# A change to a kernel

A Trainium2 kernel in raw Bass. Each change is traced through the code before it is run; then its result is given, and at the end why.

## The inputs

From the reference program:

~~~python
D_MODEL = 1024
BATCH = 1
SEQ = 256
DEPTH = 1
D_MIX = D_MODEL
NSA_HEADS = 8
NSA_KV_GROUPS = 2
NSA_HEAD_DIM = 64
NSA_HPG = NSA_HEADS // NSA_KV_GROUPS
CMP_BLOCK = 32
CMP_STRIDE = 16
CMP_HIDDEN = 256
SLC_BLOCK = 64
SLC_TOPK = 8
WINDOW = 512
FORCE_SCORE = 1e4
GLA_HEADS = 4
GLA_DK = 64
GLA_DV = 128
GLA_GATE_RANK = 16
GLA_TAU = 16.0
GLA_CHUNK = 64
ROPE_THETA = 500000.0
ROT_DIM = NSA_HEAD_DIM // 4
D_FF = 2816
CONV_W = 3
EPS = 1e-6
Q_BLOCK = 64
NEG = -1e30
NSA_Q_W = NSA_HEADS * NSA_HEAD_DIM
NSA_KV_W = NSA_KV_GROUPS * NSA_HEAD_DIM
GLA_QK_W = GLA_HEADS * GLA_DK
GLA_V_W = GLA_HEADS * GLA_DV
IN_SPLITS = [NSA_Q_W, 6 * NSA_KV_W, 3 * NSA_HEADS, GLA_QK_W, GLA_QK_W, GLA_V_W, GLA_GATE_RANK, GLA_V_W]
D_IN = sum(IN_SPLITS)
GRID_W = 64
D_CONV = 1024
CONV_WIDTH = 3
N_HEADS = 8
N_KV_HEADS = 2
HEAD_DIM = 128
AXIS_DIM = HEAD_DIM // 2
ROPE_THETA_2 = 10000.0
Q_BLOCK_2 = 128
D_Q = N_HEADS * HEAD_DIM
D_KV = N_KV_HEADS * HEAD_DIM
N_GROUPS = 8
EXPERTS_PER_GROUP = 8
def setup_inputs(seed=0):
    out = dict(first_inputs(seed))
    for name, value in second_inputs(seed + 1).items():
        if name != "x":
            out[name + "_2"] = value
    return out
def setup_inputs(seed=0):
    import zlib
    import numpy as np
    out = dict(_drawn_inputs(seed))
    spreads = {}
    factors = {'nsa_q_norm': 3.837,
     'nsa_k_norm': 4.188,
     'cmp_pos_k': 5.382,
     'norm1_g_2': 2.675,
     'q_norm_g_2': 8.0,
     'k_norm_g_2': 8.0,
     'norm2_g_2': 3.097}
    for name, (base, spread) in spreads.items():
        noise = np.random.default_rng([zlib.crc32(name.encode()), seed]).standard_normal(out[name].shape)
        drawn = base * np.exp(spread * noise) if base else spread * noise
        out[name] = __import__('jax').numpy.asarray(drawn.astype(out[name].dtype))
    for name, factor in factors.items():
        out[name] = (out[name] * factor).astype(out[name].dtype)
    return out
~~~

## The kernel

This version passes the check below. Parts that the changes do not touch are left out, as marked.

~~~python
from contextlib import ExitStack
import numpy as np
import concourse.bass as bass
from concourse import mybir
F32 = mybir.dt.float32
I32 = mybir.dt.int32
U32 = mybir.dt.uint32
ALU = mybir.AluOpType
ACT = mybir.ActivationFunctionType
AX = mybir.AxisListType
P = 128
S = 256
D = 1024
KC = D // P
EPS = 1e-6
NEG = -1e30
QH, HD, G = 8, 64, 2
# ... lines 18 to 20 left out
TAU = 16.0
# ... lines 22 to 28 left out
NE, NG, EPG, DE = 64, 8, 8, 512
CAP = 32
ROUNDS = S // CAP
PAIRS = NE // 2
UNITS_PAIR = 6
# ... lines 34 to 77 left out
UNITS = ["cmp_in", "kv_tok", "q_tok", "gqk", "cmp1k", "cmp1v", "gv", "gout", "wout0", "wout1"]
U_FFN = len(UNITS)
# ... lines 80 to 84 left out
UNIT = {n: i for i, n in enumerate(UNITS)}
RING = 4
RING_SLOT = ([_u % RING for _u in range(U_FFN)] + [2 + _k % 2 for _k in range(FCH // 2)] + [0, 1, 3]
# ... lines 88 to 96 left out
PROD = {n: i for i, (n, _) in enumerate(PRODUCTS)}
BANKS = [(2 * (_i % 2), 2 * (_i % 2) + 1) for _i in range(len(PRODUCTS))]
# ... lines 99 to 126 left out
def two_blocks(nc, t, out):
    with ExitStack() as ctx:
        def sb(name, shape, dt=F32):
            return ctx.enter_context(nc.sbuf_tensor(name, shape, dt))
        def sem(name):
            return ctx.enter_context(nc.semaphore(name))
        ps = ctx.enter_context(nc.psum_tensor("ps", [P, 8, 512], F32))
        arena = sb("arena", [P, 11, 4096])
        h = sb("h", [P, 2, D])
        hT = sb("hT", [P, KC, S])
        consts = sb("consts", [P, N_KEPT])
        gcol = sb("gcol", [P, 4, KC])
        router_w = sb("router_w", [P, KC, NG + NE])
        wgate2 = sb("wgate2", [P, S])
        ssq = sb("ssq", [P, 2, 2])
        msq = sb("msq", [P, 2])
        rms = sb("rms", [P, 2])
        rstd = sb("rstd", [P, 2])
        tail = sb("tail", [P, 64])
        moe_hid = sb("moe_hid", [P, DE])
# ... lines 147 to 153 stand in the diff
        def by_pairs(z):
            return z.rearrange("p (j g d) -> p g j d", g=G, j=4)
        def gla_index(head, half):
            return (head % 2) * 4 + (head // 2) * 2 + half
        flat0 = arena[:, 0:3, :].rearrange("p a b -> p (a b)")
        flat1 = arena[:, 6:9, :].rearrange("p a b -> p (a b)")
        def carve(flat):
            at = [0]
            def take(*shape):
                n = int(np.prod(shape))
                v = flat[:, at[0]:at[0] + n]
                at[0] += n
                assert at[0] <= flat.shape[1]
                if len(shape) == 2:
                    v = v.rearrange("p (a b) -> p a b", a=shape[0])
                elif len(shape) == 3:
# ... lines 170 to 240 left out
        cbz, o2T = b1(KC, S), b1(KC, S)
# ... lines 242 to 244 left out
        mrg = xn2.rearrange("p a b -> p (a b)").rearrange("p (c s) -> p c s", c=KC)
        def down_at(i):
            place = ((arena[:, 6, :], arena[:, 7, :], flat1[:, 10240:12288], dense_slot("downA"), dense_slot("downB"),
                      dense_slot("downC"))[(0, 0, 1, 1, 2, 3, 3, 4, 4, 5, 5)[i]])
            at = (0, 1, 0, 1, 0, 0, 1, 0, 1, 0, 1)[i] * 2048
            return place[:, at:at + 2048].rearrange("p (a n) -> p a n", a=2)
        x_sums7 = [x_sum_0, z_s.rearrange("p a (b s) -> p (a b) s", s=P).rearrange("p (i c) s -> p i c s", i=2)]
        w_sum_a = xn2.rearrange("p a b -> p (a b)").rearrange("p (c n) -> p c n", c=4)
        r1_, r2_, r3_, r4_ = moe_turned[:, 0, :], moe_turned[:, 1, :], moe_hid[:], moe_y[:]
        m_tok = flat1[:, 0:2 * D].rearrange("p (a n) -> p a n", a=2)
        g_tok = cbz.rearrange("p a b -> p (a b)").rearrange("p (a n) -> p a n", a=2)
        def bank7(g, product):
            return ps[:, 4 * (g % 2) + BANK7[product], :]
        def dense_slot(name):
# ... lines 259 to 267 stand in the diff
        m1 = carve(moe_turned.rearrange("p a b -> p (a b)"))
        lg = m1(2, NG + NE)
        g8, e8 = m1(2, 8), m1(2, 8)
# ... lines 271 to 278 left out
        selw = wgate2[:].rearrange("p (a k s) -> p a k s", a=2, k=2)
        def w_sum(i, j):
            last_up = dense_slot(f"up{NPAIR - 1}")
# ... lines 282 to 288 stand in the diff
                return ps[:, ((5, 6), (7, 2))[half][c // 4] if k == 1 else 4 + 2 * half + c // 4, (c % 4) * P:(c % 4 + 1) * P]
            bank = c // 2
            return ps[:, bank, (c % 2) * S + half * P:(c % 2) * S + (half + 1) * P]
# ... lines 292 to 294 left out
        dense_used = sem("dense_used")
        moe_loaded = [sem(f"moe_loaded{i}") for i in range(NSLOT)]
# ... lines 297 to 342 left out
        acc_ready, sel_ready, selw_ready = sem("acc_ready"), sem("sel_ready"), sem("selw_ready")
        gathered, xg_ready = sem("gathered"), sem("xg_ready")
        up_half, down_half = sem("up_half"), sem("down_half")
        up_filled, silu_ready, hid_ready, hid_turned, aT_ready = (sem(n) for n in (
# ... lines 347 to 353 stand in the diff
            return t[w][:, c0:c0 + n].rearrange("(p c) n -> p c n", c=KC)
        def w_nat_view(w, c0, n):
            return t[w][:, c0:c0 + n].rearrange("(c p) n -> p c n", p=P)
        w_down = t["w_down"].rearrange("(a p) n -> p a n", p=P)
        def unit_loads(name, slot):
            full = dense_at(slot).rearrange("p (c n) -> p c n", c=KC)
            if name[:2] == "up":
                k = int(name[2:])
                up = dense_at(slot).rearrange("p (c g n) -> p c g n", c=KC, g=2)
                return [(up[:, :, g, :], w_in_view("w_up", g * FF + k * 256, 256)) for g in range(2)]
            if name[:4] == "down":
                a = {"downA": 10, "downB": 14, "downC": 18}[name]
                return [(dense_at(slot).rearrange("p (a n) -> p a n", a=4), w_down[:, a:a + 4, :])]
# ... lines 367 to 392 left out
        def _(sp):
            for half in range(2):
                sp.dma_start(h_res[:, half, :], t["x"][half * P:(half + 1) * P, :]).then_inc(x_in, 16)
            def released(u):
                return u + 1
            def static_units(lo, hi):
                for u in range(lo, hi):
                    if slot_before(u) is not None:
                        sp.wait_ge(dense_used, released(slot_before(u)))
                    for dst, src in unit_loads(UNITS[u], RING_SLOT[u]):
                        sp.dma_start(dst, src).then_inc(dense_loaded[RING_SLOT[u]], 16)
            sp.dma_start(consts[:, 0:P], t["consts"][:, 0:P]).then_inc(ident_in, 16)
            static_units(0, 1)
            sp.dma_start(consts[:, P:N_KEPT], t["consts"][:, P:N_KEPT]).then_inc(consts_in, 16)
            sp.dma_start(consts_rest, t["consts"][:, N_KEPT:N_CONST]).then_inc(consts_in, 16)
            static_units(1, U_FFN + 3)
            sp.wait_ge(hT_dve, 12)
            sp.wait_ge(hT_act, 12)
            sp.dma_start(arena[:, 6, :].rearrange("p (a n) -> p a n", a=4), w_down[:, 0:4, :]).then_inc(down_loaded, 16)
            static_units(U_FFN + 3, U_FFN + 4)
            sp.dma_start(arena[:, 7, :].rearrange("p (a n) -> p a n", a=4), w_down[:, 4:8, :]).then_inc(down_loaded, 16)
            static_units(U_FFN + 4, U_FFN + 5)
            sp.dma_start(down_at(4), w_down[:, 8:10, :]).then_inc(down_loaded, 16)
            static_units(U_FFN + 5, U_FFN + 6)
            static_units(UNIT["downA"], UNIT["downB"])
            static_units(U_FFN + 6, U_FFN + 7)
            static_units(UNIT["downB"], UNIT["downC"])
            static_units(U_FFN + 7, UNIT["downA"])
            static_units(UNIT["downC"], len(UNITS))
            def load_half(slot, pair, k):
                lo = (0, 0, 2048, 2048, 0, 2048)[k]
                src = t[("w1", "w3", "w1", "w3", "w2", "w2")[k]][2 * pair:2 * pair + 2, :, lo:lo + 2048]
                return sp.dma_start(MOE_SLOTS[slot].rearrange("p (e n) -> p e n", e=2), src.rearrange("e p n -> p e n"))
# ... lines 426 to 454 stand in the diff
            with nc.sync.If(fullest > CAP):
                with nc.sync.Fori(0, (ROUNDS - 1) * PAIRS) as i:
                    g = i % PAIRS
                    sp.wait_ge(y_filled, i + PAIRS)
                    for k in range(UNITS_PAIR):
                        load_whole(k, k, bass.ds(g * 2 + k % 2, 1)).then_inc(over_loaded, 16)
            for half in range(2):
                for n, done in ((0, out_dve), (1, out_act)):
                    sp.wait_ge(done, half + 1)
                    sp.dma_start(out[half * P:(half + 1) * P, n * 512:(n + 1) * 512], h[:, half, n * 512:(n + 1) * 512]
                                 ).then_inc(out_done, 16)
            sp.wait_ge(out_done, 64)
        @block.gpsimd
        def _(pool):
# ... lines 469 to 471 left out
            for i, n in enumerate(("attn_norm", "ffn_norm", "norm1_g_2", "norm2_g_2")):
                pool.dma_start(gcol[:, i, :], t[n].rearrange("o (p c) -> p (o c)", c=KC)).then_inc(gcol_in, 16)
# ... lines 474 to 490 left out
            pool.dma_start(router_w[:, :, 0:NG], t["w_group_2"].rearrange("(c p) n -> p c n", p=P)).then_inc(late_in, 16)
            pool.dma_start(router_w[:, :, NG:], t["w_router_2"].rearrange("(c p) n -> p c n", p=P)).then_inc(late_in, 16)
            for half in range(2):
                for n in range(2):
                    pool.wait_ge(bank_emptied_dve, emptied("D", PROD[f"wo_h{half}"], n))
                    nc.gpsimd.tensor_copy(
                        h[:, half, :].rearrange("p (c n) -> p n c", c=KC)[:, n * 64:(n + 1) * 64, :],
                        h_res[:, half, n * 512:(n + 1) * 512].rearrange("p (n c) -> p n c", c=KC)).then_inc(h_moved, 1)
        GCOL_IN, ROWS_IN, SMALL_IN, GAINS_IN, LATE_IN = 16 * 4, 16 * 9, 16 * 3, 16 * 2, 16 * 4
        @block.tensor
        def _(pe):
# ... lines 502 to 515 left out
            def wait_bank(step, bank):
                prior = earlier(step)
                if prior is not None:
                    eng = PRODUCTS[prior][1][bank]
                    pe.wait_ge(emptied_sem[eng], emptied(eng, prior, bank))
            unreleased = []
            def release_last():
                while unreleased:
                    pe.wait_ge(bank_filled, filled(unreleased.pop(0), 1))
                    pe.sem_inc(dense_used, 1)
            def part(name, xT, rows, q):
                u, step = UNIT[name], PROD[name]
# ... lines 528 to 531 left out
                at = BANKS[step][bank]
                if q % 2 == 0:
                    wait_bank(step, bank)
# ... lines 535 to 563 left out
            for c in range(KC):
                r0 = 64 * (c % 2)
                last = mm(ps[r0:r0 + 40, 1, 0:S], w[:, c, 256:296], hT[:, c, :], start=(c < 2), stop=(c >= KC - 2),
                          skip_group_check=True)
            last.then_inc(bank_filled, 1)
            pe.wait_ge(bank_filled, filled(0, 1))
            pe.sem_inc(dense_used, 1)
# ... lines 571 to 617 left out
            pe.sem_inc(dense_used, 2)
# ... lines 619 to 637 left out
            def out_of1(k):
# ... lines 639 to 643 left out
                at = (j % 2) * S
                for kb in range(2):
                    for g in range(G):
                        r, vcol = slice(HD * g, HD * g + HD), br * 256 + P + g * HD
                        last = mm(ps[r, 2, at + kb * P:at + S], zkv[:, kb, vcol:vcol + HD],
                                  pT[:, k % 2, g, kb * S:kb * P + S], start=(br == 0 and kb == 0), stop=False,
                                  skip_group_check=True)
                if br == 1:
                    r = slice(64 * (j % 2), 64 * (j % 2) + 64)
                    last = mm(ps[:, 2, at:at + S], vblk[r, :], pcT[r, j // 2, :], start=False, stop=True,
                              skip_group_check=True)
# ... lines 655 to 662 left out
            def gla_ds(odd):
                r0 = L * odd
                for hh in range(GH):
                    for half in range(2 - odd):
                        col = (hh // 2 * 2 + half) * P
                        last = mm(ps[GDK * (hh % 2):GDK * (hh % 2) + GDK, 3, col:col + P],
                                  khat[r0:r0 + L, half, hh * GDK:(hh + 1) * GDK],
                                  gv[r0:r0 + L, half, hh * GDV:(hh + 1) * GDV], start=True, stop=True,
                                  skip_group_check=True)
                last.then_inc(ds_filled, 1)
            def gla_out(e):
                r0 = GDK * e
                for n in range(4):
# ... lines 676 to 679 left out
                    for c in (2 * half, 2 * half + 1):
# ... lines 681 to 683 left out
                        last = mm(ps[t0:t0 + L, 3, col:col + P], qt[r0:r0 + GDK, hh // 2, c * L:(c + 1) * L],
                                  state[r0:r0 + GDK, hh // 2, c - 1, :], start=False, stop=(c % 2 == 1),
                                  skip_group_check=True)
# ... lines 687 to 691 left out
            def wout(half, n, gla, between=None):
                w = slot_view(UNIT[f"wout{n}"])
                at = BANKS[PROD[f"wout_h{half}"]][n]
                for c in (4, 5, 6, 7) if gla else (0, 2, 1, 3):
                    x = oT_gla[:, c - 4, :] if gla else oT_nsa[:, c, :]
                    last = mm(ps[:, at, :], x[:, half * P:(half + 1) * P], w[:, c, :], start=(c == 4), stop=(c == 3),
                              skip_group_check=True)
# ... lines 699 to 816 left out
            def ffn_up(s, loaded, k):
                slot = RING_SLOT[U_FFN + s]
                up = dense_at(slot).rearrange("p (c g n) -> p c g n", c=KC, g=2)
                pe.wait_ge(dense_loaded[slot], loaded)
                for a in range(2):
# ... lines 822 to 828 left out
                    if a == 0:
                        pe.wait_ge(ff_filled, 2 * k)
                        pe.sem_inc(dense_used, 1)
# ... lines 832 to 843 left out
            for n in range(2):
                pe.wait_ge(bank_filled, filled(PROD["wout_h1"], n))
                pe.sem_inc(dense_used, 1)
# ... lines 847 to 889 left out
            for i in range(NPAIR):
                last = down_mm(2, i, act_all[:, 2 * i + 1, 0:P], down_at(i)[:, 1, 0:512])
                if i == 1:
                    pe.wait_ge(ff_down, 2)
                    pe.sem_inc(dense_used, 1)
# ... lines 895 to 898 left out
            for n, i in enumerate((5, 6, 7, 8, 9, 10, 0, 1, 2, 3, 4)):
# ... lines 900 to 903 left out
                if i in (6, 8, 10):
                    last.then_inc(dense_used, 1)
# ... lines 906 to 969 left out
            def seven(g, x, release):
# ... lines 971 to 976 left out
                for n, product in enumerate(ORDER7):
# ... lines 978 to 991 left out
                    for c in range(4):
# ... lines 993 to 996 left out
                        last = mm(bank7(g, product), lhs, rhs, start=(c == 0 and product not in (2, 3)), stop=(c == 3),
                                  skip_group_check=True)
                        if c == 0 and product == 5:
                            release()
                        if c == 0 and product == 3:
                            pe.wait_ge(seven_filled, count7(g, ORDER7, 2))
                            pe.sem_inc(dense_used, 1)
# ... lines 1004 to 1008 left out
            def release_seven(g):
                pe.wait_ge(seven_filled, count7(g, ORDER7, 4))
                pe.sem_inc(dense_used, 1)
# ... lines 1012 to 1028 left out
            def wo(half, n):
                u, step = UNIT[f"wo{n}"], PROD[f"wo_h{half}"]
# ... lines 1031 to 1045 left out
            def logits(half, n):
# ... lines 1047 to 1052 left out
                for c in range(4 * n, 4 * n + 4):
                    last = mm(ps[:, 6 - half, 0:NG + NE], hT[:, c, half * P:(half + 1) * P], router_w[:, c, :],
                              start=(c == 0), stop=(c == KC - 1))
# ... lines 1056 to 1068 left out
            pe.sem_inc(dense_used, 1)
            wo(1, 1)
            pe.wait_ge(bank_filled, filled(PROD["wo_h1"], 1))
            pe.sem_inc(dense_used, 1)
            logits(1, 0)
            turn_h(1, 1, (4, 3))
            pe.wait_ge(assigned, 1)
# ... lines 1076 to 1092 stand in the diff
                for c in range(4 * half, 4 * half + 4):
                    for k in range(4):
                        w, at = (units[2 * half + k // 2], (k % 2) * 2048 + (c % 4) * DE) if halved else (units[k], c * DE)
                        last = mm(ps[k * CAP:(k + 1) * CAP, UP, :], x[:, c, (k % 2) * CAP:(k % 2 + 1) * CAP],
                                  w[:, at:at + DE], start=(c == 0), stop=(c == KC - 1))
                last.then_inc(done, 1)
            def turn_pair(done):
                for half in range(2):
                    turn(ps[:, HT, 256 + half * P:256 + (half + 1) * P], selw[:, half, :, :].rearrange("p k s -> p (k s)"),
                         ident)
                rows = hid.rearrange("p (n m) -> p m n", m=4)
                for m in range(4):
                    last = turn(ps[:, HT, m * 64:(m + 1) * 64], rows[:, m, :], ident[0:64, 0:64])
                last.then_inc(done, 1)
            def expert_down(a, units, halved, half, done):
                for m in range(2 * half, 2 * half + 2):
                    for k in range(4):
                        w, at = (units[4 + half], (k % 2) * 2048 + (m % 2) * D) if halved else (units[4 + k % 2], m * D)
                        at += (k // 2) * 512
                        last = mm(ps[k * CAP:(k + 1) * CAP, DN, :], a[:, m * 64 + (k % 2) * CAP:m * 64 + (k % 2 + 1) * CAP],
                                  w[:, at:at + 512], start=(m == 0), stop=(m == 3))
                last.then_inc(done, 1)
            def scatter(sT, done, by_half=False):
                for half in range(2):
                    for n in range(2):
                        rows = slice(64 * n, 64 * n + 64)
                        last = mm(ps[:, 2 * half + n, :], sT[rows, half * P:(half + 1) * P], moe_y[rows, :],
# ... lines 1120 to 1131 stand in the diff
            mm(ps[:, 7, 0:NE], before, assign[:, 1, :], start=False, stop=True).then_inc(ranks_ready, 1)
            mm(ps[:, 6, NE:2 * NE], ones, assign[:, 0, :], start=True, stop=False)
            mm(ps[:, 6, NE:2 * NE], ones, assign[:, 1, :], start=False, stop=True).then_inc(ranks_ready, 1)
# ... lines 1135 to 1204 stand in the diff
            steps = [0]
            def then(ins):
                steps[0] += 1
                ins.then_inc(dve_step, 1)
# ... lines 1209 to 1215 left out
            def norm_rows(k, dst, half):
                n = 2 * k + half + 1
                col = slice(half, half + 1)
# ... lines 1219 to 1223 left out
            def norm_take(k, half=None):
                if k == 0:
                    dve.wait_ge(gcol_in, GCOL_IN)
                for c in (0, 1, 4, 5) if half is None else (0, 1, 2, 3):
                    dve.wait_ge(xT_turned, 4 * k + (c // 2 + 1 if half is None else 2 * half + 1))
                    if half is None:
                        b = ps[:, c // 2, (c % 2) * S:(c % 2 + 1) * S]
                        v.tensor_scalar(hT[:, c, :], b, gcol[:, k, c:c + 1], None, ALU.mult).then_inc(hT_dve, 1)
# ... lines 1232 to 1234 left out
            def filled_bank(name, bank):
                step = PROD[name]
                dve.wait_ge(bank_filled, filled(step, bank))
# ... lines 1238 to 1407 left out
            v.tensor_tensor(pc16, pc16, mxc.unsqueeze(2).to_broadcast([P, 16, NCMP]), ALU.subtract).then_inc(cmp_masked, 1)
# ... lines 1409 to 1423 left out
            v.tensor_tensor(pc16, pc16, wtc.unsqueeze(2).to_broadcast([P, 16, NCMP]), ALU.mult).then_inc(cmp_scaled, 1)
# ... lines 1425 to 1454 left out
            v.tensor_tensor(ogla.rearrange("p (a b) -> p a b", b=P), ogla.rearrange("p (a b) -> p a b", b=P),
                            ogla_r.unsqueeze(2).to_broadcast([P, 8, P]), ALU.mult).then_inc(gla_on, 1)
# ... lines 1457 to 1522 left out
            def sum_weights(i):
                for n, first in (("downA", 5), ("downB", 7), ("downC", 9)):
                    if i == first:
                        dve.wait_ge(dense_loaded[RING_SLOT[UNIT[n]]], dense_loads(UNIT[n]))
# ... lines 1527 to 1776 left out
            def route_half(half):
# ... lines 1778 to 1785 left out
                then(v.tensor_tensor(e.rearrange("p (a b) -> p a b", a=NG), l[:, NG:].rearrange("p (a b) -> p a b", a=NG),
                                     gohb[:, half, :].unsqueeze(2).to_broadcast([P, NG, EPG]), ALU.add))
# ... lines 1788 to 1792 left out
                v.tensor_tensor(assign[:, half, :], oh1[:, half, :], oh2[:, half, :], ALU.add).then_inc(assigned, 1)
            def slots_half(half):
                dve.wait_ge(assigned, half + 1)
# ... lines 1796 to 1809 stand in the diff
                        last = v.tensor_scalar(selw[:, half, :, k * CAP:(k + 1) * CAP], iota.unsqueeze(1).to_broadcast([P, 2, CAP]),
                                               slot[:, half, e0(k)], wmat[:, half, e0(k)], ALU.is_equal, ALU.mult)
                last.then_inc(done, 1)
# ... lines 1813 to 1815 left out
            add_last(1, 0)
            take_h(0, 5, 4)
            route_half(0)
# ... lines 1819 to 1831 stand in the diff
            dve.wait_ge(grp_exp, 2)
            v.reciprocal(pg, gsum)
            dve.wait_ge(top_exp, 1)
            then(v.tensor_scalar(den, ex, 1.0, None, ALU.add))
# ... lines 1836 to 1845 stand in the diff
            for half in range(2):
                last = v.scalar_tensor_tensor(wmat[:, half, :], oh2[:, half, :], w2t[:, half, :], oh1[:, half, :],
                                              ALU.mult, ALU.add)
            then(last)
# ... lines 1850 to 1863 stand in the diff
                dve.wait_ge(scattered, SCATTERED_FIRST)
                with nc.vector.Fori(0, (ROUNDS - 1)) as r:
                    v.tensor_scalar(slot, slot, -float(CAP), None, ALU.add).then_inc(over_slot, 1)
                    dve.wait_ge(over_slot, r + 1)
# ... lines 1868 to 1877 stand in the diff
                        v.tensor_tensor(hid, silu, ps[64:128, UP, :], ALU.mult).then_inc(hid_ready, 1)
                        dve.wait_ge(hid_turned, i + PAIRS + 1)
                        v.tensor_copy(moe_turned[:, 0, :], ps[:, HT, :]).then_inc(aT_ready, 1)
                        dve.wait_ge(y_filled, i + PAIRS + 1)
                        v.tensor_copy(moe_y[:], ps[:, DN, :]).then_inc(y_ready, 1)
                        dve.wait_ge(scattered, i + SCATTERED_FIRST + 1)
                        v.memset(tail[:, 9:10], 0.0)
            for half in range(2):
                dve.wait_ge(scattered, PAIRS + half)
                v.tensor_copy(h[:, half, 0:512], ps[:, 2 * half, :]).then_inc(out_dve, 1)
        @block.scalar
        def _(act):
# ... lines 1890 to 1895 left out
            def squares(half, n, junk, second=1):
# ... lines 1897 to 1902 left out
                else:
                    a_(rms[:, col], ssq[:, half, n:n + 1], ACT.Sqrt, scale=1.0 / D, bias=msq[:, col]).then_inc(rms_ready, 1)
            def norm_take(k, half=None):
                for c in (2, 3, 6, 7) if half is None else (4, 5, 6, 7):
                    act.wait_ge(xT_turned, 4 * k + (c // 2 + 1 if half is None else 2 * half + 2))
                    if half is None:
                        b = ps[:, c // 2, (c % 2) * S:(c % 2 + 1) * S]
                        a_(hT[:, c, :], b, ACT.Copy, scale=gcol[:, k, c:c + 1]).then_inc(hT_act, 1)
# ... lines 1911 to 1913 left out
            def filled_bank(name, bank):
                step = PROD[name]
                act.wait_ge(bank_filled, filled(step, bank))
# ... lines 1917 to 1929 left out
            a_(zkv[:, 1, :], b, ACT.Copy).then_inc(bank_emptied_act, 1)
# ... lines 1931 to 1950 left out
            for c in range(2):
                for k in range(4):
                    last = a_(khatT[:, c, k * L:(k + 1) * L], cum[:, c, k * L:(k + 1) * L], ACT.Exp,
                              scale=-1.0 / TAU, bias=blast[:, c, k:k + 1])
            last.then_inc(exps_ready, 1)
            b = filled_bank("gqk", 1)
            a_(gk.rearrange("p a b -> p (a b)"), b, ACT.Copy).then_inc(bank_emptied_act, 1)
            act.wait_ge(tile_turned, TURNED["qk"])
            a_(kT.rearrange("p a b -> p (a b)"), ps[:, 6, :], ACT.Copy).then_inc(qkT_act, 1)
            a_(qT[:, 2:4, :].rearrange("p a b -> p (a b)"), ps[:, 5, :], ACT.Copy).then_inc(qkT_act, 1)
# ... lines 1961 to 1969 left out
            def take_turned(k):
# ... lines 1971 to 1973 left out
                a_(pT[:, k % 2, 0, :], ps[:, 6, 0:384], ACT.Copy).then_inc(pT_act, 1)
            def take_out(j):
                act.wait_ge(o1, 2 * j + 2)
                r0, at = HD * (j % 2), (j % 2) * S
# ... lines 1978 to 1993 left out
            a_(gv[:, 1, :], b, ACT.Copy).then_inc(bank_emptied_act, 1)
            act.wait_ge(cmp_masked, 2)
            a_(pc.rearrange("p (x n) -> p x n", n=32)[:, :, 0:NCMP], pc.rearrange("p (x n) -> p x n", n=32)[:, :, 0:NCMP],
               ACT.Exp, scale=SC).then_inc(cmp_exp, 1)
# ... lines 1998 to 2000 left out
            a_(sil[:, 0:2, :].rearrange("p a b -> p (a b)"), b, ACT.Copy).then_inc(bank_emptied_act, 1)
            act.wait_ge(tile_turned, TURNED["probs"])
            a_(pcT.rearrange("p a b -> p (a b)"), ps[:, 6, :], ACT.Copy).then_inc(pcT_ready, 1)
# ... lines 2004 to 2013 left out
            a_(sil[:, 2:4, :].rearrange("p a b -> p (a b)"), b, ACT.Copy).then_inc(bank_emptied_act, 1)
# ... lines 2015 to 2035 left out
            def ffn_step(k, s):
                for a in range(2):
                    act.wait_ge(ff_filled, 2 * k + a + 1)
                    act.wait_ge(ff_act, 2 * k + 1)
                    for g in range(2):
                        c = 2 * k + a + g * FCH
                        a_(conv_y[:, a, g, :], ps[:, 2 * s + a, g * S:(g + 1) * S], ACT.Identity,
                           scale=prm[:, 1, bass.ds(c, 1)], bias=prm[:, 1, bass.ds(c + 44, 1)]
# ... lines 2044 to 2061 left out
            def empty2(name, bank):
                b = filled_bank(name, bank)
                m = int(name[-1])
                if name in ("q0", "q1"):
                    a_(z2[:, 1, 512 * m:512 * (m + 1)], b, ACT.Copy).then_inc(bank_emptied_act, 1)
                elif name == "kv2":
                    a_(z2[:, 1, 1024:1280], b[:, 0:256], ACT.Copy)
                    a_(v2[:, 1, :], b[:, 256:512], ACT.Copy).then_inc(bank_emptied_act, 1)
# ... lines 2070 to 2074 left out
            for kind, a, q in SCHEDULE2:
                if kind == "part":
# ... lines 2077 to 2085 left out
                    if a[:2] == "cx" and q == 3:
# ... lines 2087 to 2090 left out
                        for c in range(4):
                            last = a_(z_s[:, c, :], u_s[:, c, :], ACT.Copy,
                                      scale=prm[:, 1, 96 + 4 * m + c:97 + 4 * m + c])
# ... lines 2094 to 2100 left out
                else:
# ... lines 2102 to 2111 left out
                    if k >= 2:
                        i = k - 2
                        act.wait_ge(o2, i + 1)
                        a_(o2T[:, i, :], ps[:, 7, (i % 2) * S:(i % 2 + 1) * S], ACT.Copy).then_inc(o2T_ready, 1)
            def gate(g):
# ... lines 2117 to 2119 left out
                a_(r1_, bank7(g, 1), ACT.Copy).then_inc(seven_copied, 1)
# ... lines 2121 to 2131 left out
            for k, (half, n, bank) in enumerate(((0, 0, 0), (1, 1, 1), (0, 1, 4), (1, 0, 7))):
                act.wait_ge(m_turned, k + 1)
                a_(mrg[:, 4 * n:4 * n + 4, half * P:(half + 1) * P], ps[:, bank, :].rearrange("p (c s) -> p c s", c=4),
                   ACT.Copy).then_inc(mrg_ready, 1)
# ... lines 2136 to 2138 left out
            def take_h(half, n, bank):
                lo = 2 * n * half
                act.wait_ge(h_turned, 2 * half + n + 1)
                a_(hT[:, 4 * n + lo:4 * n + 4, half * P:(half + 1) * P],
                   ps[:, bank, lo * P:512].rearrange("p (c s) -> p c s", s=P), ACT.Copy).then_inc(hT_act, 1)
# ... lines 2144 to 2149 left out
            last_squares(1, 1)
            take_h(1, 1, 3)
            act.wait_ge(top_diff, 1)
            for half in range(2):
# ... lines 2154 to 2174 stand in the diff
                    a_(silu, ps[0:64, UP, :], ACT.Silu).then_inc(silu_ready, 1)
                act.wait_ge(scattered, (ROUNDS - 1) * PAIRS + SCATTERED_FIRST)
            for half in range(2):
                act.wait_ge(scattered, PAIRS + half)
                a_(h[:, half, 512:1024], ps[:, 2 * half + 1, :], ACT.Copy).then_inc(out_act, 1)
SHAPES = {
# ... lines 2181 to 2187 left out
    "w1_2": (NE, P, KC * DE), "w3_2": (NE, P, KC * DE), "w2_2": (NE, P, (DE // P) * D),
# ... lines 2189 to 2204 left out
~~~

## The check

Each version is built for the chip and then run in the instruction-level simulator with its race detector on. The run must end, and the outputs must be finite and agree with the reference within bounds. A version can fail by a data race, a semaphore race, a deadlock, NaN or inf, wrong values, a read of memory that it has not written, or a refusal by the build. The simulator fills memory that was never written with NaN and refuses most reads of bytes that still belong to an earlier tile. The race detector takes semaphore waits and drains, with what follows from them, as order. Queue order serves between TensorE's matmuls and transposes, except in the row-tile case below; on another engine it does not order a compute instruction's write after an earlier compute instruction's read, whatever the distance. It also counts as data races, when nothing orders them, two engines on one PSUM bank and 32-partition quadrant, reads included; two matmuls from different row tiles of one tiling mode into one bank and quadrant; and two Pool instructions in which different Q7 cores both read or both write the same 16 partitions, the cores being counted from each operand's start partition. A wait on an engine's compute instruction covers its earlier compute instructions. Most reads of SBUF or PSUM bytes last written under another tensor's name are refused, padding included.

## Change 1, to the kernel above

~~~diff
--- before.py
+++ after.py
@@ -147,7 +147,7 @@
         moe_turned = sb("moe_turned", [P, 2, 512])
         moe_y = sb("moe_y", [P, 512])
         route = sb("route", [P, 2 * NE * 2 + 1])
-        sel_first = sb("sel_first", [P, 2, P])
+        sel = sb("sel", [P, 2, 2 * CAP])
         def const(name, rows=P):
             lo, hi = CONST_AT[name]
             return consts[0:rows, lo:hi] if hi <= N_KEPT else consts_rest[0:rows, lo - N_KEPT:hi - N_KEPT]
@@ -259,9 +259,15 @@
             return dense_at(RING_SLOT[UNIT[name]])
         MOE_SLOTS = [arena[:, i, :] for i in (0, 1, 2, 4, 5, 6, 7, 9, 10, 8, 3)]
         NSLOT = len(MOE_SLOTS)
+        SLOTS_EVEN, SLOTS_ODD = (1, 2, 3, 0, 4, 5), (6, 7, 8, 0, 9, 10)
+        def moe_slot(p, k):
+            return ((SLOTS_EVEN if p else (0, 1, 2, 3, 4, 5)), SLOTS_ODD)[p % 2][k]
+        def moe_turn(p, k):
+            at = moe_slot(p, k)
+            return sum(moe_slot(q, j) == at for q in range(p + 1) for j in range(UNITS_PAIR))
         HALVED = (0, PAIRS - 1)
-        xg = [hT[:, :, b * P:(b + 1) * P] for b in range(2)]
-        sel = [sel_first, router_w[:].rearrange("p c n -> p (c n)")[:, 0:2 * P].rearrange("p (a s) -> p a s", a=2)]
+        LOOPED = range(1, PAIRS - 1)
+        xg = hT[:, :, 0:2 * CAP]
         kept = carve(route)
         slot, wmat = kept(2, NE), kept(2, NE)
         cmax = kept(1).bitcast(I32)
@@ -282,7 +288,7 @@
             return last_up[:, j * 512:(j + 1) * 512] if i % 2 else (moe_turned[:, 0, :], moe_turned[:, 1, :], moe_hid[:])[j]
         u2, u3 = moe_y[:], moe_hid[:]
         silu, hid = moe_hid[64:128, :], moe_hid[0:64, :]
-        aT, selwT = moe_turned[:, :, 0:256], moe_turned[:, :, 256:512]
+        aT, selwT = moe_turned[:, 0, 0:256], moe_turned[:, 0, 256:512]
         UP, GT, DN, HT = 4, 5, 6, 7
         def norm_bank(k, c, half):
             if k:
@@ -347,7 +353,7 @@
             "up_filled", "silu_ready", "hid_ready", "hid_turned", "aT_ready"))
         y_filled, y_ready, scattered = sem("y_filled"), sem("y_ready"), sem("scattered")
         over_slot, over_loaded = sem("over_slot"), sem("over_loaded")
-        SEL_FIRST, SCATTERED_FIRST = PAIRS // 2 + 1, PAIRS + 1
+        SEL_FIRST, SCATTERED_FIRST = PAIRS + 1, PAIRS + 1
         out_dve, out_act = sem("out_dve"), sem("out_act")
         block = ctx.enter_context(nc.Block())
         def w_in_view(w, c0, n):
@@ -426,29 +432,31 @@
             def load_whole(slot, k, expert):
                 src = t[("w1", "w1", "w3", "w3", "w2", "w2")[k]][expert, :, :]
                 return sp.dma_start(MOE_SLOTS[slot], src.rearrange("o p n -> p (o n)"))
-            def moe_wait(unit):
-                if unit < 3:
+            def moe_wait(pair, k):
+                at = moe_slot(pair, k)
+                if moe_turn(pair, k) > 1:
+                    prior, j = next((q, j) for q in (pair, pair - 1, pair - 2) for j in range(UNITS_PAIR)
+                                    if (q, j) != (pair, k) and moe_slot(q, j) == at)
+                    if prior in HALVED:
+                        sp.wait_ge((up_half, up_half, up_filled, up_filled, down_half, y_filled)[j], prior + 1)
+                    else:
+                        sp.wait_ge((up_filled, up_filled, up_filled, up_filled, y_filled, y_filled)[j], prior + 1)
+                elif at < 3:
                     sp.wait_ge(attn2_done, 1)
-                elif unit in (5, 6):
+                elif at in (5, 6):
                     sp.wait_ge(m_turned, 4)
-                elif unit == NSLOT - 1:
+                elif at == NSLOT - 1:
                     sp.wait_ge(gathered, 1)
-                elif unit < NSLOT:
-                    sp.wait_ge(dense_used, released(UNIT[{3: "wao0", 4: "wao1", 7: "wo0", 8: "wo1", 9: "wo1"}[unit]]))
                 else:
-                    pair, k = divmod(unit - NSLOT, UNITS_PAIR)
+                    sp.wait_ge(dense_used, released(UNIT[{3: "wao0", 4: "wao1", 7: "wo0", 8: "wo1", 9: "wo1"}[at]]))
+            for pair in range(PAIRS):
+                for k in (0, 1, 2, 4, 5, 3) if pair in (1, 2) else range(UNITS_PAIR):
+                    moe_wait(pair, k)
                     if pair in HALVED:
-                        sp.wait_ge((up_half, up_half, up_filled, up_filled, down_half, y_filled)[k], pair + 1)
+                        load = load_half(moe_slot(pair, k), pair, k)
                     else:
-                        sp.wait_ge((up_filled, up_filled, up_filled, up_filled, y_filled, y_filled)[k], pair + 1)
-            for unit in range(PAIRS * UNITS_PAIR):
-                moe_wait(unit)
-                pair, k = divmod(unit, UNITS_PAIR)
-                if pair in HALVED:
-                    load = load_half(unit % NSLOT, pair, k)
-                else:
-                    load = load_whole(unit % NSLOT, k, slice(2 * pair + k % 2, 2 * pair + k % 2 + 1))
-                load.then_inc(moe_loaded[unit % NSLOT], 16)
+                        load = load_whole(moe_slot(pair, k), k, slice(2 * pair + k % 2, 2 * pair + k % 2 + 1))
+                    load.then_inc(moe_loaded[moe_slot(pair, k)], 16)
             sp.wait_ge(slots_ready, 1)
             fullest = nc.sync.value_load(cmax[0:1, 0:1], min_val=0, max_val=S)
             sp.wait_ge(scattered, SCATTERED_FIRST)
@@ -1076,17 +1084,16 @@
             mm(ps[:, 6, 0:NE], before, assign[:, 0, :], start=True, stop=True).then_inc(ranks_ready, 1)
             logits(1, 1)
             hview = h.rearrange("p a (c n) -> p a c n", c=KC)
-            def gather_slice(s, bank):
-                for i in range(4):
-                    c = 4 * (s % 2) + i
+            def gather_pair():
+                for c in range(KC):
                     for half in range(2):
-                        last = mm(ps[:, bank, i * P:(i + 1) * P], hview[:, half, c, :], sel[s // 2 % 2][:, half, :],
+                        last = mm(ps[:, GT, c * 2 * CAP:(c + 1) * 2 * CAP], hview[:, half, c, :], sel[:, half, :],
                                   start=(half == 0), stop=(half == 1))
                 last.then_inc(gathered, 1)
-            def gather_first(s, half):
-                for i in range(4):
-                    last = mm(ps[:, 2 + s, i * P:(i + 1) * P], hview[:, half, 4 * s + i, :], sel[0][:, half, :],
-                              start=(half == 0 and i == 0), stop=(half == 1), skip_group_check=True)
+            def gather_first(half):
+                for c in range(KC):
+                    last = mm(ps[:, 2 + c // 4, (c % 4) * 2 * CAP:(c % 4 + 1) * 2 * CAP], hview[:, half, c, :], sel[:, half, :],
+                              start=(half == 0 and c % 4 == 0), stop=(half == 1), skip_group_check=True)
                 if half:
                     last.then_inc(gathered, 1)
             def expert_up(x, units, halved, half, done):
@@ -1120,12 +1127,11 @@
                                   start=False, stop=False, skip_group_check=True)
                     if half or by_half:
                         last.then_inc(done, 1)
-            def wait_unit(unit):
-                pe.wait_ge(moe_loaded[unit % NSLOT], 16 * (unit // NSLOT + 1))
+            def wait_unit(p, k):
+                pe.wait_ge(moe_loaded[moe_slot(p, k)], 16 * moe_turn(p, k))
             pe.wait_ge(sel_ready, 1)
             pe.wait_ge(h_moved, 2)
-            for s in range(2):
-                gather_first(s, 0)
+            gather_first(0)
             mm(ps[:, 7, 0:NE], ones, assign[:, 0, :], start=True, stop=False)
             mm(ps[:, 0, :], ident, h_res[:, 0, 0:512], start=True, stop=False, skip_group_check=True)
             pe.wait_ge(assigned, 2)
@@ -1135,70 +1141,84 @@
             mm(ps[:, 1, :], ident, h_res[:, 0, 512:1024], start=True, stop=False, skip_group_check=True)
             pe.wait_ge(sel_ready, 2)
             pe.wait_ge(h_moved, 4)
-            for s in range(2):
-                gather_first(s, 1)
-            for p in range(PAIRS):
-                units = [MOE_SLOTS[(UNITS_PAIR * p + k) % NSLOT] for k in range(UNITS_PAIR)]
+            gather_first(1)
+            def pair_step(p):
+                units = [MOE_SLOTS[moe_slot(p, k)] for k in range(UNITS_PAIR)]
                 halved = p in HALVED
-                x = xg[p // 2 % 2][:, :, (p % 2) * 64:(p % 2 + 1) * 64]
                 for half in range(2):
-                    if halved:
-                        wait_unit(UNITS_PAIR * p + 2 * half)
-                        wait_unit(UNITS_PAIR * p + 2 * half + 1)
-                    elif not half:
-                        for k in range(4):
-                            wait_unit(UNITS_PAIR * p + k)
+                    for k in (2 * half, 2 * half + 1) if halved else range(0 if half else 4):
+                        wait_unit(p, k)
                     if p and not half:
                         pe.wait_ge(hid_ready, p)
-                    if p % 2 == 0:
-                        pe.wait_ge(xg_ready, p + 1 + half if p else 2)
-                    expert_up(x, units, halved, half, (up_half, up_filled)[half])
+                    if not half:
+                        pe.wait_ge(xg_ready, p + 2)
+                    expert_up(xg, units, halved, half, (up_half, up_filled)[half])
                     if p and half == (p < PAIRS - 1):
                         pe.wait_ge(y_ready, p)
-                        scatter(selwT[:, (p - 1) % 2, :], scattered)
+                        scatter(selwT, scattered)
                 if p == 0:
                     for n in range(2):
                         rows = h[:, 1, :].rearrange("p (c n) -> p n c", c=KC)[:, n * 64:(n + 1) * 64, :]
                         mm(ps[:, 2 + n, :], ident, rows, start=True, stop=False, skip_group_check=True)
                     pe.wait_ge(slots_ready, 1)
-                if p + 2 < PAIRS:
-                    if p % 2 == 0:
-                        pe.wait_ge(sel_ready, p // 2 + 3)
+                if p + 1 < PAIRS:
+                    pe.wait_ge(sel_ready, p + 3)
                     pe.wait_ge(xg_ready, p + 2)
-                    gather_slice(p + 2, GT)
+                    gather_pair()
                 pe.wait_ge(selw_ready, p + 1)
                 pe.wait_ge(hid_ready, p + 1)
                 turn_pair(hid_turned)
                 pe.wait_ge(aT_ready, p + 1)
                 for half in range(2):
-                    if halved:
-                        wait_unit(UNITS_PAIR * p + 4 + half)
-                    elif not half:
-                        wait_unit(UNITS_PAIR * p + 4)
-                        wait_unit(UNITS_PAIR * p + 5)
-                    expert_down(aT[:, p % 2, :], units, halved, half, (down_half, y_filled)[half])
+                    for k in (4 + half,) if halved else range(4, 4 if half else 6):
+                        wait_unit(p, k)
+                    expert_down(aT, units, halved, half, (down_half, y_filled)[half])
+            def pair_turn(p, i):
+                units = [MOE_SLOTS[moe_slot(p, k)] for k in range(UNITS_PAIR)]
+                def loaded(k):
+                    step = moe_turn(p + 2, k) - moe_turn(p, k)
+                    pe.wait_ge(moe_loaded[moe_slot(p, k)], i * (16 * step) + 16 * moe_turn(p, k))
+                for k in range(4):
+                    loaded(k)
+                pe.wait_ge(hid_ready, i * 2 + p)
+                pe.wait_ge(xg_ready, i * 2 + (p + 2))
+                expert_up(xg, units, False, 0, up_half)
+                expert_up(xg, units, False, 1, up_filled)
+                pe.wait_ge(y_ready, i * 2 + p)
+                scatter(selwT, scattered)
+                pe.wait_ge(sel_ready, i * 2 + (p + 3))
+                gather_pair()
+                pe.wait_ge(selw_ready, i * 2 + (p + 1))
+                pe.wait_ge(hid_ready, i * 2 + (p + 1))
+                turn_pair(hid_turned)
+                pe.wait_ge(aT_ready, i * 2 + (p + 1))
+                loaded(4)
+                loaded(5)
+                expert_down(aT, units, False, 0, down_half)
+                expert_down(aT, units, False, 1, y_filled)
+            pair_step(0)
+            with nc.tensor.Fori(0, len(LOOPED) // 2) as i:
+                pair_turn(1, i)
+                pair_turn(2, i)
+            pair_step(PAIRS - 1)
             pe.wait_ge(y_ready, PAIRS)
-            scatter(selwT[:, (PAIRS - 1) % 2, :], scattered, by_half=True)
+            scatter(selwT, scattered, by_half=True)
             fullest = nc.tensor.value_load(cmax[0:1, 0:1], min_val=0, max_val=S)
             with nc.tensor.If(fullest > CAP):
                 with nc.tensor.Fori(0, (ROUNDS - 1) * PAIRS) as i:
                     pe.wait_ge(sel_ready, i + SEL_FIRST + 1)
-                    for c in range(KC):
-                        for half in range(2):
-                            last = mm(ps[:, GT, c * 64:(c + 1) * 64], hview[:, half, c, :], sel[0][:, half, 0:64],
-                                      start=(half == 0), stop=(half == 1))
-                    last.then_inc(gathered, 1)
+                    gather_pair()
                     pe.wait_ge(over_loaded, i * 96 + 96)
-                    pe.wait_ge(xg_ready, i + PAIRS + 1)
-                    expert_up(xg[0], MOE_SLOTS, False, 0, up_half)
-                    expert_up(xg[0], MOE_SLOTS, False, 1, up_filled)
+                    pe.wait_ge(xg_ready, i + PAIRS + 2)
+                    expert_up(xg, MOE_SLOTS, False, 0, up_half)
+                    expert_up(xg, MOE_SLOTS, False, 1, up_filled)
                     pe.wait_ge(hid_ready, i + PAIRS + 1)
                     turn_pair(hid_turned)
                     pe.wait_ge(aT_ready, i + PAIRS + 1)
-                    expert_down(aT[:, 0, :], MOE_SLOTS, False, 0, down_half)
-                    expert_down(aT[:, 0, :], MOE_SLOTS, False, 1, y_filled)
+                    expert_down(aT, MOE_SLOTS, False, 0, down_half)
+                    expert_down(aT, MOE_SLOTS, False, 1, y_filled)
                     pe.wait_ge(y_ready, i + PAIRS + 1)
-                    scatter(selwT[:, 0, :], scattered)
+                    scatter(selwT, scattered)
         @block.vector
         def _(dve):
             v = nc.vector
@@ -1796,14 +1816,14 @@
                 dve.wait_ge(ranks_ready, half + 1)
                 then(v.scalar_tensor_tensor(slot[:, half, :], ps[:, 6 + half, 0:NE], 1.0, assign[:, half, :], ALU.add, ALU.mult))
             iota = const("slot_iota")
-            def choose(e0, n, buf, done, halves=(0, 1)):
+            def choose(e0, done, halves=(0, 1)):
                 for half in halves:
-                    for k in range(n):
-                        last = v.tensor_scalar(sel[buf][:, half, k * CAP:(k + 1) * CAP], iota, slot[:, half, e0(k)],
+                    for k in range(2):
+                        last = v.tensor_scalar(sel[:, half, k * CAP:(k + 1) * CAP], iota, slot[:, half, e0(k)],
                                                rstd[:, half:half + 1], ALU.is_equal, ALU.mult)
                 last.then_inc(done, 1)
-            def quad(q):
-                return lambda k: slice(4 * q + k, 4 * q + k + 1)
+            def experts(p):
+                return lambda k: slice(2 * p + k, 2 * p + k + 1)
             def weigh(e0, done):
                 for half in range(2):
                     for k in range(2):
@@ -1819,13 +1839,13 @@
             add_last(1, 1)
             take_h(1, 4, 2)
             slots_half(0)
-            choose(quad(0), 4, 0, sel_ready, (0,))
+            choose(experts(0), sel_ready, (0,))
             norm_rows(3, None, 1)
             route_half(1)
             v.tensor_scalar(ngm, g8[:, :, 0:1], -1.0, None, ALU.mult)
             v.tensor_tensor(dv, e8[:, :, 1:2], e8[:, :, 0:1], ALU.subtract).then_inc(top_diff, 1)
             slots_half(1)
-            choose(quad(0), 4, 0, sel_ready, (1,))
+            choose(experts(0), sel_ready, (1,))
             dve.wait_ge(ranks_ready, 3)
             then(v.tensor_reduce(cmax_f, ps[:, 6, NE:2 * NE], AX.X, ALU.max))
             v.tensor_copy(cmax, cmax_f).then_inc(slots_ready, 1)
@@ -1836,10 +1856,10 @@
             then(v.reciprocal(rden, den))
             then(v.tensor_tensor(w1t, pg, rden, ALU.mult))
             then(v.tensor_tensor(w2t, w1t, ex, ALU.mult))
-            dve.wait_ge(gathered, 2)
-            v.tensor_tensor(xg[0][:, 4:8, :], ps[:, 3, :].rearrange("p (c s) -> p c s", c=4),
-                            gcol[:, 3, 4:8].unsqueeze(2).to_broadcast([P, 4, P]), ALU.mult).then_inc(xg_ready, 1)
-            choose(quad(1), 4, 1, sel_ready)
+            dve.wait_ge(gathered, 1)
+            v.tensor_tensor(xg[:, 4:8, :], ps[:, 3, 0:256].rearrange("p (c s) -> p c s", c=4),
+                            gcol[:, 3, 4:8].unsqueeze(2).to_broadcast([P, 4, 2 * CAP]), ALU.mult).then_inc(xg_ready, 1)
+            choose(experts(1), sel_ready)
             for half in range(2):
                 last = v.tensor_scalar(oh1[:, half, :], oh1[:, half, :], w1t[:, half, :], None, ALU.mult)
             then(last)
@@ -1850,14 +1870,14 @@
             dve.wait_ge(slots_ready, 1)
             fullest = nc.vector.value_load(cmax[0:1, 0:1], min_val=0, max_val=S)
             for p in range(PAIRS):
-                if p % 2 == 0 and p + 4 < PAIRS:
-                    dve.wait_ge(gathered, p + 2)
-                    choose(quad(p // 2 + 2), 4, p // 2 % 2, sel_ready)
-                weigh(lambda k: slice(2 * p + k, 2 * p + k + 1), selw_ready)
+                if p and p + 1 < PAIRS:
+                    dve.wait_ge(gathered, p + 1)
+                    choose(experts(p + 1), sel_ready)
+                weigh(experts(p), selw_ready)
                 dve.wait_ge(silu_ready, p + 1)
                 v.tensor_tensor(hid, silu, ps[64:128, UP, :], ALU.mult).then_inc(hid_ready, 1)
                 dve.wait_ge(hid_turned, p + 1)
-                v.tensor_copy(moe_turned[:, p % 2, :], ps[:, HT, :]).then_inc(aT_ready, 1)
+                v.tensor_copy(moe_turned[:, 0, :], ps[:, HT, :]).then_inc(aT_ready, 1)
                 dve.wait_ge(y_filled, p + 1)
                 v.tensor_copy(moe_y[:], ps[:, DN, :]).then_inc(y_ready, 1)
             with nc.vector.If(fullest > CAP):
@@ -1868,10 +1888,10 @@
                     v.memset(tail[:, 9:10], 0.0)
                     with nc.vector.Fori(0, PAIRS) as g:
                         i = r * PAIRS + g
-                        choose(lambda k: bass.ds(g * 2 + k, 1), 2, 0, sel_ready)
+                        choose(lambda k: bass.ds(g * 2 + k, 1), sel_ready)
                         weigh(lambda k: bass.ds(g * 2 + k, 1), selw_ready)
                         dve.wait_ge(gathered, i + PAIRS + 1)
-                        v.tensor_tensor(xg[0][:, :, 0:64], ps[:, GT, :].rearrange("p (c s) -> p c s", c=KC),
+                        v.tensor_tensor(xg, ps[:, GT, :].rearrange("p (c s) -> p c s", c=KC),
                                         gcol[:, 3, :].unsqueeze(2).to_broadcast([P, KC, 64]), ALU.mult).then_inc(xg_ready, 1)
                         dve.wait_ge(silu_ready, i + PAIRS + 1)
                         dve.wait_ge(selw_ready, i + PAIRS + 1)
@@ -2154,21 +2174,19 @@
                 a_(gexp[:, half, :], lg[:, half, 0:NG], ACT.Exp, bias=ngm[:, half, :],
                    accum_out=gsum[:, half, :]).then_inc(grp_exp, 1)
             a_(ex, dv, ACT.Exp).then_inc(top_exp, 1)
-            def take_slice(s, bank):
-                act.wait_ge(gathered, s + 1)
-                for i in range(4):
-                    c = 4 * (s % 2) + i
-                    last = a_(xg[s // 2 % 2][:, c, :], ps[:, bank, i * P:(i + 1) * P], ACT.Copy, scale=gcol[:, 3, c:c + 1])
+            def take_pair(p, bank, n):
+                act.wait_ge(gathered, p + 1)
+                for c in range(n):
+                    last = a_(xg[:, c, :], ps[:, bank, c * 2 * CAP:(c + 1) * 2 * CAP], ACT.Copy, scale=gcol[:, 3, c:c + 1])
                 last.then_inc(xg_ready, 1)
-            take_slice(0, 2)
+            take_pair(0, 2, 4)
             act.wait_ge(slots_ready, 1)
             fullest = nc.scalar.value_load(cmax[0:1, 0:1], min_val=0, max_val=S)
             for p in range(PAIRS):
                 act.wait_ge(up_filled, p + 1)
                 a_(silu, ps[0:64, UP, :], ACT.Silu).then_inc(silu_ready, 1)
-                if p + 2 < PAIRS:
-                    act.wait_ge(xg_ready, p + 2)
-                    take_slice(p + 2, GT)
+                if p + 1 < PAIRS:
+                    take_pair(p + 1, GT, KC)
             with nc.scalar.If(fullest > CAP):
                 with nc.scalar.Fori(0, (ROUNDS - 1) * PAIRS) as i:
                     act.wait_ge(up_filled, i + PAIRS + 1)
~~~

### Trace

1. Hunks in order.
- `sel` [P,2,64] replaces `sel_first`.
- `moe_slot`, `moe_turn`: fixed slots by pair parity; index 0 is shared by every k=3.
- One `xg` (hT columns 0:64), no second `sel`.
- `aT`, `selwT` single, in `moe_turned[:, 0]`.
- `SEL_FIRST` = 33.
- SP: `moe_wait(pair, k)` with `prior`; load order changed for pairs 1, 2.
- PE: `gather_pair` (bank GT=5, one `gathered` increment), `gather_first` (banks 2, 3, one increment), `wait_unit(p, k)`, `pair_step`, `pair_turn` inside `Fori(0, 15)`, overflow waits.
- DVE: `choose` for two experts, changed `gathered` waits, copy into `moe_turned[:, 0]`.
- ACT: `take_pair`, `xg_ready` wait removed.

2. Slots. Pair 0: 0,1,2,3,4,5. Odd pairs: 6,7,8,0,9,10. Even pairs from 2: 1,2,3,0,4,5. `moe_turn` for index 0: p+1 at (p,3), p≥1, so step 2; `loaded(3)` for p=1 gives 32i+32, at i=14 (pair 29) 480 = 16·30. For p=2: 32i+48, pair 30 gives 496 = 16·31. Index 6: turn 1 at pair 1, step 1, pair 29 gives 240 = 16·15. Index 1: turn 2 at pair 2, pair 30 gives 256. Pair 31 (halved): index 0 turn 32, wait 512. All match the load counts.

3. `prior` search. It tries q=pair first, but slots within a pair are distinct, so it moves on. (1,3): prior (0,0), `up_half` ≥ 1. (2,0): index 1, prior (0,1), `up_half` ≥ 1. (2,1): index 2, prior (0,2), `up_filled` ≥ 1. (2,2): index 3, prior (0,3). (2,3): prior (1,3), `up_filled` ≥ 2. (2,4): (0,4), `down_half` ≥ 1; (2,5): `y_filled` ≥ 1. (3,0): (1,0), `up_filled` ≥ 2. Each wait follows the last matmul reading that slot. The previous load of the slot was waited for by PE before those matmuls, so only one DMA per semaphore is in flight.

4. First-use waits for pair 1: index 6 `m_turned`, 7, 8, 9 `dense_used`, 10 `gathered` ≥ 1. Index 10 is `arena[:, 3]`; why it needs `gathered` depends on left-out lines (`h_res`). In the old code `gathered` ≥ 1 fired after slice 0's second half, later than the matmuls reading `h_res[:, 0, ...]`. Now it fires at the end of `gather_first(1)`, also later than these. The order holds.

5. Deadlock on SP? Pair 1 loads k=0,1,2,4,5,3: k=5 needs `gathered` 1, k=3 needs `up_half` 1, both from pair 0, whose loads are all issued. Pair 2: k=4,5 need pair 0's down; k=3 needs `up_filled` 2, pair 1 is fully loaded. Pair 3 in plain order: k=3 waits `up_filled` 3, then k=4 waits `y_filled` 2. Pair 2 is loaded already, so no cycle forms.

6. Counters. `gathered`: 1 from `gather_first`, then p+2 after pair p's gather, ending at 32; the overflow wait i+33 agrees. `sel_ready`: 2 for pair 0, 3 for pair 1, p+3 for pair p+1, ending at 33 = `SEL_FIRST`. `xg_ready`: ACT and DVE give 2 for pair 0, `take_pair(p+1)` gives p+3, ending at 33; overflow waits i+34.

7. Semaphore race on `xg_ready`? Two engines increment it. PE waits for 2 at p=0. The third increment needs `up_filled` ≥ 1, which follows that wait, so 2 can only be ACT plus DVE. Nobody waits for 1. Closed by `act.wait_ge(up_filled, p + 1)`.

8. `xg` single buffer. ACT's `take_pair(p+1)` writes after `up_filled` ≥ p+1 and `gathered` ≥ p+2, both after pair p's up matmuls. PE reads after `xg_ready` ≥ p+2 (`i*2 + p + 2` in the loop, pair 30 gives 32). The first write to hT columns 0:64 follows `gathered` ≥ 1, later on PE than `logits(1, 1)`.

9. Bank GT. `gather_pair` for pair p+1 overwrites what `take_pair(p)` read; `xg_ready` ≥ p+2 earlier in the same step covers it. Accumulation: each c has start on half 0, stop on half 1, back to back; later starts clear bits but not data, as the Trainium skill's "PSUM — Partial Sum Buffer" states. `gather_first` starts once per bank (c=0, 4), columns 0:256. ACT reads bank 2, DVE bank 3, and p=0's matmuls into banks 2, 3 come after `xg_ready` ≥ 2.

10. `sel` single buffer. `choose(experts(1))` follows `gathered` ≥ 1; `choose(p+1)` follows `gathered` ≥ p+1, the gather of pair p. PE gathers after `sel_ready` ≥ p+3. Who writes `sel` first: both halves by `choose(experts(0))`, all 64 columns.

11. `moe_turned[:, 0]` single buffer. DVE writes it for pair p after `hid_turned` ≥ p+1. Readers of pair p−1's data: `expert_down` of p−1, and `scatter(selwT)` issued in step p before `turn_pair`. In `pair_turn` the order is up, up, scatter, gather, turn. At pair 31, `half == (p < PAIRS - 1)` is half 0, so scatter again precedes the turn. Waiting on the turn's increment covers earlier PE instructions. Scatter's read is covered by `y_ready` ≥ p, issued on DVE after the `aT_ready` copy.

12. Neighbours on DVE. The weigh for p writes `selw`, read by `turn_pair` of p−1, covered by `hid_turned` ≥ p waited in the previous trip. `moe_y` is rewritten after `y_filled` ≥ p+1, later than the scatter of p−1. Does `choose` read `slot` safely? `slots_half` uses `then`, as before. DVE waits `gathered` ≥ p+1 at the top of trip p; that gather sits in step p−1, already past. Bank UP: `hid_ready` ≥ p covers DVE's read, and through `silu_ready` ACT's.

13. The removed `act.wait_ge(xg_ready, p + 2)`. It ordered ACT's write of `xg` after DVE's. Now `take_pair(1)` rewrites chunks 4..7 after `up_filled` ≥ 1, which follows PE's `xg_ready` ≥ 2. Later ACT rewrites follow its own earlier writes through the same chain via PE.

14. PE loop. Waits are `i * const + const`, the form the overflow loop already has (`i * 96 + 96`); increments are constants. `pair_turn` omits the `xg_ready` wait before the gather, but the same value is waited at its top. Shapes: `expert_up` takes `x[:, c, 0:32]` or `32:64`, inside the 64 columns. `ps[:, 3, 0:256]` as 4×64 matches the broadcast [P,4,64]. Overflow uses indices 0..5 after `scattered` ≥ 33; scatters total 31+2 = 33. SBUF shrinks by 512 bytes per partition.

15. Forecast. No hazard is left open in the printed lines. The riskiest new access is the DVE copy into the single `moe_turned[:, 0, :]` while the previous scatter reads `selwT`; `dve.wait_ge(hid_turned, p + 1)` closes it. The shared index 0 is closed by the `up_filled` wait at prior+1. The version should pass.

Verdict before the run: it passes the check (chance of passing: 85 in 100).

### Result

The version passed the check. It also gave the right result on a Trainium2 chip.

## Why change 1 passed

A near version failed with a data race:

~~~text
PsumBankConflict: PSUM bank conflict (core 0): Activation READ(ps) and the earlier DVE READ(ps) both use PSUM bank 2, partitions 0-31, and nothing orders them: the earlier instruction is DVE instruction #663 and engine Activation is only synchronized with DVE instructions through #655.
Prior Instruction I-4013 : DVE TensorTensor wait:S[gathered]>=1 out=[dt.float32@hT_set+1024:[[2048, 128], [256, 4], [1, 64]]] in=[dt.float32@ps_set+1280:[[4096, 128], [1, 256]], dt.float32@gcol_set+28:[[32, 128], [1, 4], [0, 64]]] op=AluOpType.mult  update:S[xg_ready]++1
[cut]
~~~

From that version to this one (the hunks that bear on the fault; 3 others are left out):

~~~diff
--- before.py
+++ after.py
@@ -1085,10 +1085,15 @@
             logits(1, 1)
             hview = h.rearrange("p a (c n) -> p a c n", c=KC)
-            def gather_pair(bank, halves=(0, 1)):
+            def gather_pair():
                 for c in range(KC):
-                    for half in halves:
-                        last = mm(ps[:, bank, c * 2 * CAP:(c + 1) * 2 * CAP], hview[:, half, c, :], sel[:, half, :],
-                                  start=(half == 0 and (len(halves) == 2 or c == 0)), stop=(half == 1), skip_group_check=True)
-                if halves[-1]:
+                    for half in range(2):
+                        last = mm(ps[:, GT, c * 2 * CAP:(c + 1) * 2 * CAP], hview[:, half, c, :], sel[:, half, :],
+                                  start=(half == 0), stop=(half == 1))
+                last.then_inc(gathered, 1)
+            def gather_first(half):
+                for c in range(KC):
+                    last = mm(ps[:, 2 + c // 4, (c % 4) * 2 * CAP:(c % 4 + 1) * 2 * CAP], hview[:, half, c, :], sel[:, half, :],
+                              start=(half == 0 and c % 4 == 0), stop=(half == 1), skip_group_check=True)
+                if half:
                     last.then_inc(gathered, 1)
             def expert_up(x, units, halved, half, done):
@@ -1127,5 +1132,5 @@
             pe.wait_ge(sel_ready, 1)
             pe.wait_ge(h_moved, 2)
-            gather_pair(2, (0,))
+            gather_first(0)
             mm(ps[:, 7, 0:NE], ones, assign[:, 0, :], start=True, stop=False)
             mm(ps[:, 0, :], ident, h_res[:, 0, 0:512], start=True, stop=False, skip_group_check=True)
@@ -1137,5 +1142,5 @@
             pe.wait_ge(sel_ready, 2)
             pe.wait_ge(h_moved, 4)
-            gather_pair(2, (1,))
+            gather_first(1)
             def pair_step(p):
                 units = [MOE_SLOTS[moe_slot(p, k)] for k in range(UNITS_PAIR)]
@@ -1853,5 +1858,5 @@
             then(v.tensor_tensor(w2t, w1t, ex, ALU.mult))
             dve.wait_ge(gathered, 1)
-            v.tensor_tensor(xg[:, 4:8, :], ps[:, 2, 256:512].rearrange("p (c s) -> p c s", c=4),
+            v.tensor_tensor(xg[:, 4:8, :], ps[:, 3, 0:256].rearrange("p (c s) -> p c s", c=4),
                             gcol[:, 3, 4:8].unsqueeze(2).to_broadcast([P, 4, 2 * CAP]), ALU.mult).then_inc(xg_ready, 1)
             choose(experts(1), sel_ready)
~~~

The first gather is the place most open to a fault, because two engines empty its result at once. ScalarE's `take_pair(0, 2, 4)` and VectorE's `tensor_tensor` into `xg[:, 4:8, :]` each wait only on `gathered` ≥ 1, so nothing orders one after the other.

The deciding rule is in the Trainium skill, "PSUM — Partial Sum Buffer": two engines on one bank and 32-partition quadrant collide, reads against reads included, even on disjoint columns. The message applies the same rule.

The near version gathered all 8 chunks of 64 columns into bank 2, and VectorE read `ps[:, 2, 256:512]`. I-4013 is that read: it waits on `gathered>=1`, updates `xg_ready`, and its offset 1280 is 2·512 + 256. The ScalarE side is cut from the message; it is likely the first copy of `take_pair(0, 2, 4)`.

This version keeps them apart by bank: `gather_first` writes `ps[:, 2 + c // 4, ...]`, so chunks 0 to 3 land in bank 2 and chunks 4 to 7 in bank 3, and VectorE reads `ps[:, 3, 0:256]`. The kernel before the change had the same split, through `ps[:, 2 + s, ...]` and `ps[:, 3, :]`. Later gathers fill all of `GT`, but in the first round ScalarE alone reads it, and in the overflow loop VectorE alone.

The trace in hindsight. The forecast was right. Step 9 decided it with "ACT reads bank 2, DVE bank 3", though it did not state the bank rule, and step 15 ranked the single `moe_turned[:, 0, :]` as riskiest instead. Two remarks are too broad, without harm: step 1 says every k=3 shares index 0, but pair 0's k=3 uses index 3, as step 2 lists; and step 15 credits `up_filled` for index 0, whose first reuse, (1,3), waits on `up_half`, as step 3 says. The counts recompute: 480, 496, 240, 256, 512; `gathered` 32, `sel_ready` 33, `xg_ready` 33, `scattered` 33; 512 bytes saved. Step 4 rested on left-out lines for what lives in `arena[:, 3, :]`, step 12 on the left-out body of `then`, and step 14 on the builder accepting the loop's waits by likeness to `i * 96 + 96`. The pass settles all three for these inputs; whether the overflow branch executed is not shown.

To carry over. When a change shrinks a matmul result so that it would fit one PSUM bank, check whether ScalarE and VectorE both empty it after the same wait; they need different banks or quadrants, or an order between them, since disjoint columns do not suffice.
